# A change to a kernel

A Trainium2 kernel in raw Bass. Each change is traced through the code before it is run; then its result is given, and at the end why.

## The inputs

From the reference program:

~~~python
D_MODEL = 1024
BATCH = 1
SEQ = 256
DEPTH = 2
CHUNK = 64
N_A_LAYERS = DEPTH // 2
N_B_LAYERS = DEPTH - N_A_LAYERS
MIX_WIDTH = D_MODEL
MEM_TOKENS = 256
MEM_HEADS = 4
MEM_WIDTH = D_MODEL // 4
MEM_HEAD_DIM = MEM_WIDTH // MEM_HEADS
A_WIDTH = MIX_WIDTH - MEM_WIDTH
A_HEADS = 4
A_HEAD_DIM = A_WIDTH // A_HEADS
A_CONV = 4
B_HEAD_DIM = 64
B_HEADS = A_WIDTH // B_HEAD_DIM
B_WIDTH = B_HEADS * B_HEAD_DIM
BAND_CHUNKS = 9
BAND = BAND_CHUNKS * CHUNK
KV_PAD = BAND - CHUNK
MAX_REL = 128
REL_SIZE = MAX_REL + CHUNK
D_FF = ((8 * D_MODEL // 3 + 127) // 128) * 128
FFN_CONV = 3
A_IN = 4 * A_WIDTH + 2 * A_HEADS + MEM_WIDTH
B_IN = B_WIDTH + MEM_WIDTH
EPS = 1e-6
D_FF_2 = 2816
N_NORMS = 6
HEAD_DIM = 64
CONV_CH = 512
CONV_K = 31
SWA_HQ = 8
SWA_HKV = 2
SWA_G = SWA_HQ // SWA_HKV
WINDOW = 128
BLK = 128
FOX_H = 16
AB_IN = 2 * CONV_CH + SWA_HQ * HEAD_DIM + 2 * SWA_HKV * HEAD_DIM
AB_OUT = CONV_CH + SWA_HQ * HEAD_DIM
FOX_IN = 3 * FOX_H * HEAD_DIM + FOX_H
NEG = -1e30
def setup_inputs(seed=0):
    out = dict(first_inputs(seed))
    for name, value in second_inputs(seed + 1).items():
        if name != "x":
            out[name + "_2"] = value
    return out
def setup_inputs(seed=0):
    import zlib
    import numpy as np
    out = dict(_drawn_inputs(seed))
    spreads = {}
    factors = {'a_conv_b': 5.126, 'ffn_conv_b': 3.146, 'conv_ln_b_2': 3.628}
    for name, (base, spread) in spreads.items():
        noise = np.random.default_rng([zlib.crc32(name.encode()), seed]).standard_normal(out[name].shape)
        drawn = base * np.exp(spread * noise) if base else spread * noise
        out[name] = __import__('jax').numpy.asarray(drawn.astype(out[name].dtype))
    for name, factor in factors.items():
        out[name] = (out[name] * factor).astype(out[name].dtype)
    return out
~~~

## The kernel

This version passes the check below. Parts that the changes do not touch are left out, as marked.

~~~python
from contextlib import ExitStack
import concourse.bass as bass
from concourse import mybir
F32 = mybir.dt.float32
F32R = mybir.dt.float32r
BF16 = mybir.dt.bfloat16
ALU = mybir.AluOpType
ACT = mybir.ActivationFunctionType
AXX = mybir.AxisListType.X
P = 128
D = 1024
NCH = D // P
SEQ = 256
NTB = SEQ // P
HALF = 512
# ... lines 16 to 20 left out
STEPS = DFF // FW
LAST = STEPS - 1
# ... lines 23 to 34 left out
CONV_K = 31
# ... lines 36 to 38 left out
XW = 4 * (QUADS - 1) + SEQ
# ... lines 40 to 44 left out
NARROW = 264
GROUPS = {"M0": (0, 4, 512), "M1": (4, 4, 512), "GQ": (8, 2, NARROW), "VO0": (10, 4, 512), "VO1": (22, 4, 512),
# ... lines 47 to 81 left out
OUT = {"a": (34, [6, 7, 0, 1, 2, 3, 4, 5], 2), "band": (128, [6, 7, 0, 1, 2, 3, 4, 5], 4),
       "swa": (282, [4, 5, 6, 7, 0, 1, 2, 3], 4), "fox": (446, [0, 1, 2, 3, 4, 5, 6, 7], 4)}
EVENTS = ["a", 0, "band", 1, 2, "swa", 3, 4, "fox", 5]
EV = {name: n for n, name in enumerate(EVENTS)}
POST = 4
FINAL = EV[1]
FREED = {}
def count_releases():
    n = 0
    for name in ORDER:
        a, ns, _ = GROUPS[name]
# ... lines 93 to 108 left out
    for e, name in enumerate(EVENTS):
        slots = [OUT[name][0] + i for i in range(NCH)] if name in OUT else \
# ... lines 111 to 114 left out
        FREED[slots[-1]] = ("acc", 4 * e + 4)
# ... lines 116 to 122 left out
C_MIX, C_FFN, C_KV, C_FINAL, C_ACW, C_ACB, C_AHG = 0, 16, 32, 40, 48, 96, 108
C_NG2, C_LNG, C_LNB = 128, 224, 228
C_FCW = [256, 384]
C_FCB = [256 + 66, 384 + 66]
C_CW, C_CB = 512, 636
NORMS = {"a": (1, 1, 0, C_MIX), 0: (2, 2, 1, C_FFN), "kv": (3, 3, 2, C_KV), "band": (3, 4, 2, C_MIX + 8), "kv2": (3, 5, 2, C_KV),
# ... lines 129 to 134 stand in the diff
        n = min(left, P - at % P)
        out.append((at // P, at % P, n))
        at, left = at + n, left - n
    return out
# ... lines 139 to 146 left out
def width(kind):
    return 512 if kind.startswith("mem") else CAUSAL
def cuts(kind):
    return [(0, 256), (256, 512)] if kind.startswith("mem") else [(0, P), (P, CAUSAL)]
def build(nc, x, mem, norm_mix_g, norm_ffn_g, a_w_in, a_gate_b, a_conv_w, a_conv_b, a_head_g, a_w_out,
          kv_norm_g, w_kv, b_w_in, b_rel_bias, b_w_out, mem_w_kv, ffn_w_up, ffn_conv_w, ffn_conv_b,
# ... lines 153 to 156 left out
    with ctx:
        def sb(name, shape, dt=F32):
            return ctx.enter_context(nc.sbuf_tensor(name, shape, dt))
        def sem(name):
            return ctx.enter_context(nc.semaphore(name))
# ... lines 162 to 165 left out
        x_tok = sb("x_tok", [P, NTB, D])
        act_parts = sb("act_parts", [P, 2, NCH, SEQ], F32R)
# ... lines 168 to 185 left out
        ident = sb("ident", [P, P])
# ... lines 187 to 240 left out
        mem_tok = qk[:, 0:8, :].rearrange("p (b c) t -> p b (c t)", b=NTB)
# ... lines 242 to 263 left out
        vtok = vals[:, :].rearrange("p (b f) -> p b f", b=NTB)
        gate_t = [p_sb[:, b, 0:FW] for b in range(NTB)]
        hid_t = [p_sb[:, b, FW:2 * FW] for b in range(NTB)]
        gu_t = [p_sb[:, b, 0:2 * FW] for b in range(NTB)]
        gate_cv = [p_sb[:, b, 512:768].rearrange("p (k t) -> p k t", k=2) for b in range(NTB)]
# ... lines 269 to 274 stand in the diff
        gate_cv_all = pt_sb[:, 1, 512:1024].rearrange("p (k t) -> p k t", k=2)
        gate_act = p_sb[:, 0, 0:512].rearrange("p (k t) -> p k t", k=2)
        hid_all = p_sb[:, 0, 512:1024].rearrange("p (k t) -> p k t", k=2)
        half_sb = [p_sb[:, 1, part * HALF:(part + 1) * HALF].rearrange("p (k t) -> p k t", k=2) for part in range(2)]
        rstd2 = rstd[:, :].rearrange("p (a t) -> p a t", a=1).to_broadcast([P, 2, SEQ])
# ... lines 280 to 283 left out
        def out_whole(kind, c, part):
# ... lines 285 to 288 left out
            if kind.startswith("mem"):
# ... lines 290 to 292 left out
            return act_parts[:, part, c, :]
        def slot_size(t):
            return 4 * NARROW if t in NARROW_SLOTS else 2 * HALF
        two = [ctx.enter_context(nc.psum_tensor(f"two{j}", [P, 1024], F32)) for j in range(4)]
        bank = [two[j // 2][:, j % 2 * 512:(j % 2 + 1) * 512] for j in range(8)]
        acc = [[bank[0], bank[1]], [bank[2], bank[3]]]
# ... lines 299 to 304 left out
        pj, tb, st = bank[4:6], bank[6:8], bank[3]
# ... lines 306 to 308 left out
        place, before = {}, {}
# ... lines 310 to 315 left out
        hi_done = sem("hi_done")
        lo_done = sem("lo_done")
        w_tm = sem("w_tm")
        w_dn = sem("w_dn")
        pj_full = [sem(f"pj_full{b}") for b in range(NTB)]
# ... lines 321 to 324 left out
        xt_full = sem("xt_full")
        ah = sem("ah")
        al = sem("al")
# ... lines 328 to 352 left out
        ff_hi = [sem(f"ff_hi{b}") for b in range(NTB)]
        ff_lo = [sem(f"ff_lo{b}") for b in range(NTB)]
        ff_cp = [sem(f"ff_cp{b}") for b in range(NTB)]
        ff_cv = [sem(f"ff_cv{b}") for b in range(NTB)]
# ... lines 357 to 363 stand in the diff
        vec_const = sem("vec_const")
        par_ps = sem("par_ps")
        par_ready = sem("par_ready")
        qk_tap = sem("qk_tap")
# ... lines 368 to 430 left out
        def cols(c0, c=0, n=1):
            return par[:, c0 + c:c0 + c + n]
        @block.sync
        def _(sp):
            def slot_free(t):
                if t < RING:
                    return
                kind, n = FREED[t - RING]
# ... lines 439 to 448 stand in the diff
            def out_rows(phase, w):
                first, order, _ = OUT[phase]
                for i, c in enumerate(order):
                    slot_free(first + i)
                    sp.dma_start(raw[:, (first + i) % RING, 0:D], w[c * P:(c + 1) * P, :]).then_inc(landed[(first + i) % RING], 16)
            def ffn(f, w_gate, g0, w_up, u0, w_down, between=None):
                gv, uv = by_rows(w_gate), by_rows(w_up)
                for i in range(4):
                    t = FFN_AT[f] + i
                    slot_free(t)
                    dst = raw[:, t % RING, 0:2 * HALF].rearrange("p (k n) -> p k n", k=2)
                    sp.dma_start(dst[:, :, 0:FW], gv[:, 2 * i:2 * i + 2, g0:g0 + FW]).then_inc(landed[t % RING], 16)
                    sp.dma_start(dst[:, :, FW:2 * FW], uv[:, 2 * i:2 * i + 2, u0:u0 + FW]).then_inc(landed[t % RING], 16)
                for s in range(STEPS + 1):
                    if between and s in between:
                        between[s]()
                    if 1 <= s < STEPS:
                        for part, (v, n0) in enumerate(((gv, g0), (uv, u0))):
                            for i in range(2):
                                t = gate_slots(f, s) + 2 * part + i
                                slot_free(t)
                                sp.dma_start(raw[:, t % RING, 0:2 * HALF].rearrange("p (k n) -> p k n", k=4),
                                             v[:, 4 * i:4 * i + 4, n0 + s * FW:n0 + (s + 1) * FW]).then_inc(landed[t % RING], 16)
                    for sd in {LAST - 1: [], LAST: [LAST - 2, LAST - 1]}.get(s, [s - 1] if s else []):
                        for k in range(2):
                            t = down_slots(f, sd) + k
# ... lines 475 to 483 stand in the diff
            group("GQ", a_w_in[0], 4 * A_WIDTH)
            group("VO0", a_w_in[0], 2 * A_WIDTH)
            def part_rows(name, w, n0):
                for i in range(2):
                    t = PART_AT[name] + i
                    slot_free(t)
                    sp.dma_start(raw[:, t % RING, 0:2 * HALF].rearrange("p (k n) -> p k n", k=4),
                                 by_rows(w)[:, 4 * i:4 * i + 4, n0:n0 + SEQ]).then_inc(landed[t % RING], 16)
# ... lines 492 to 495 left out
            group("VO1", a_w_in[0], 2 * A_WIDTH + HALF)
            for name in ("AQ2", "AK2"):
                a_part_rows(name)
            sp.wait_ge(tabr_ready, 1)
            sp.dma_start(tab_dram, tabr).then_inc(tab_out, 16)
            group("VO2", a_w_in[0], 2 * A_WIDTH + 2 * HALF)
            out_rows("a", a_w_out[0])
            def spread_table(h):
                sp.wait_ge(tab_out, 16)
                sp.dma_start(bass.AP(tensor=tab_rows.tensor, offset=h * P * CAUSAL, ap=[[P * CAUSAL, 4], [CAUSAL, P], [1, CAUSAL]]),
                             bass.AP(tensor=tab_dram.tensor, offset=h * 512, ap=[[512, 4], [0, P], [1, CAUSAL]])).then_inc(tab_wide, 16)
            def load_relb(h):
                sp.wait_ge(acc_full, 4 * EV["a"] + 4)
                sp.wait_ge(tab_wide, 48)
# ... lines 510 to 527 left out
            for j in range(2):
                for i in range(4):
# ... lines 530 to 532 left out
                    for part in range(2):
                        n0 = HALF * (1 - part) + j * SEQ
                        sp.dma_start(dst[:, :, part * SEQ:(part + 1) * SEQ],
                                     gu[:, 2 * i:2 * i + 2, n0:n0 + SEQ]).then_inc(landed[t % RING], 16)
            def swap_keys():
                for b in range(NTB):
                    sp.wait_ge(t_free[b], TI["ABK"] + 1)
                sp.dma_start(kswap[0:64, :], qk[64:128, 4, :]).then_inc(kswap_in, 16)
                sp.dma_start(kswap[64:128, :], qk[0:64, 4, :]).then_inc(kswap_in, 16)
# ... lines 542 to 552 left out
            for b in range(NTB):
                for half in range(2):
                    sp.wait_ge(x_upd, 4 * EV[5] + 2 * b + half + 1)
                    sp.dma_start(out[0, b * P:(b + 1) * P, half * HALF:(half + 1) * HALF],
                                 x_tok[:, b, half * HALF:(half + 1) * HALF]).then_inc(stored, 16)
            sp.wait_ge(stored, 16 * 4)
        @block.gpsimd
        def _(pool):
            nc.gpsimd.memset(eps[:, 0:1], EPS)
            nc.gpsimd.memset(eps[:, 1:2], 4 * EPS)
            nc.gpsimd.memset(ident[:, :], 0.0).then_inc(ident_ready, 1)
# ... lines 564 to 647 left out
        def _(act):
            split = [0]
            def splits(upto):
                while split[0] <= min(upto, SLOTS - 1):
                    t = split[0]
                    act.wait_ge(landed[t % RING], LANDED[t])
                    n = slot_size(t)
                    nc.scalar.copy(w_hi[:, t % RING, 0:n], raw[:, t % RING, 0:n]).then_inc(hi_done, 1)
                    split[0] += 1
            def fetch_table(function):
                nc.scalar.activation(fetch[:, :], eps[:, 0:1], function)
            def moment_x(ni, b):
# ... lines 660 to 665 left out
                nc.scalar.activation(junk[:, :], x_tok[:, b, :], ACT.Square, accum_out=ssx[:, b:b + 1]).then_inc(sq_x, 1)
                act.wait_ge(sq_x, 2 * ni + b + 1)
                nc.scalar.activation(ssx[:, b:b + 1], ssx[:, b:b + 1], ACT.Sqrt, bias=eps[:, 0:1], scale=1.0 / D).then_inc(std_x, 1)
            def moment_h0(e, b):
                p, scale = e - POST, (1.0 if EVENTS[e] in OUT else 4.0) / D
# ... lines 671 to 673 left out
                nc.scalar.activation(junk[:, 0:HALF], acc[b][0], ACT.Square, scale=gain, accum_out=ssh[:, b, 0:1]).then_inc(sq_h, 1)
                act.wait_ge(sq_h, 4 * p + 2 * b + 1)
                nc.scalar.activation(msh[:, b:b + 1], ssh[:, b, 0:1], ACT.Identity, bias=bias, scale=scale).then_inc(sum_h, 1)
            def moment_h1(e, b):
                p, scale = e - POST, (1.0 if EVENTS[e] in OUT else 4.0) / D
                gain = 1.0 if EVENTS[e] in OUT else rx[:, b:b + 1]
                act.wait_ge(acc_full, 4 * e + 2 * b + 2)
                nc.scalar.activation(junk[:, HALF:D], acc[b][1], ACT.Square, scale=gain, accum_out=ssh[:, b, 1:2]).then_inc(sq_h, 1)
                act.wait_ge(sq_h, 4 * p + 2 * b + 2)
                act.wait_ge(sum_h, 2 * p + b + 1)
# ... lines 684 to 696 stand in the diff
                fetch_table(ACT.Sqrt)
                def second_block():
                    if e >= POST:
                        moment_h1(e, 1)
# ... lines 701 to 716 left out
            def rx_ready(key, b):
                act.wait_ge(rx_done, 2 * NORMS[key][2] + b + 1)
            def whole(name, b):
                act.wait_ge(pj_full[b], GI[name] + 1)
            def ffn(f, conv):
                first = FFN_AT[f]
                def silu(b):
                    whole(("ffn", f), b)
                    rx_ready(f, b)
                    nc.scalar.activation(gate_t[b], pj[b][:, 0:FW], ACT.Silu, scale=rx[:, b:b + 1]).then_inc(ff_ga[b], 1)
                def hid_hi(b):
                    act.wait_ge(t_full[b], TI[("ffn", f)] + 1)
                    nc.scalar.copy(hid_part(0, b, 0), tb[b][:, 0:2 * P].rearrange("p (k t) -> p k t", k=2)).then_inc(ff_hi[b], 1)
                def take(b):
# ... lines 731 to 733 left out
                    nc.scalar.copy(gu_t[b][:, FW:2 * FW], pj[b][:, FW:2 * FW]).then_inc(pj_free[b], 1)
                def conv_hid(b):
# ... lines 736 to 743 left out
                    nc.scalar.copy(hid_part(0, b, 0), hid_f[b]).then_inc(ff_hi[b], 1)
# ... lines 745 to 751 left out
                def second_half(part, f, s):
# ... lines 753 to 755 left out
                    nc.scalar.copy(half_sb[part], wide_half(part, 1)).then_inc(ff_half[part], 1)
                for s in range(1, STEPS):
# ... lines 758 to 782 left out
                    if s == LAST:
                        act.wait_ge(w_dn, FREED[down_slots(f, LAST - 2) + 1][1])
                    nc.scalar.copy(hid_whole(s, 0), hid_all).then_inc(ff_hid_hi, 1)
# ... lines 786 to 792 left out
            def turned(name, dst, b, n):
                act.wait_ge(t_full[b], TI[name] + 1)
                nc.scalar.copy(dst, tb[b][:, 0:n * P].rearrange("p (k t) -> p k t", k=n)).then_inc(t_free[b], 1)
# ... lines 796 to 812 left out
            def pt_copy(phase, n):
# ... lines 814 to 818 left out
                nc.scalar.copy(pt_sb[:, g % 2, :].rearrange("p (a n) -> p a n", a=2)[:, :, 0:w],
                               place[g][:, :].rearrange("p (a n) -> p a n", a=2)[:, :, 0:w]).then_inc(h_ptc, 1)
            def o_hi(phase, n):
                g, (kind, _, c) = PAIR0[phase] + n, PAIRS[phase][n]
                act.wait_ge(h_o, g + 1)
                nc.scalar.copy(out_whole(kind, c, 0), place[g][:, 0:SEQ]).then_inc(h_ohi, 1)
            def attention(phase, between=None):
                last = len(PAIRS[phase])
                for n in range(last + 2):
# ... lines 828 to 833 left out
                    if between:
                        between(n)
            def log_sigmoid(n, k):
                act.wait_ge(gates_z, n)
                nc.scalar.activation(lf_sb[:, :, 0:k], za_sb[:, :, 0:k], ACT.Exp, scale=-1.0).then_inc(gates_e, 1)
                act.wait_ge(gates_e, 2 * n - 1)
# ... lines 840 to 851 stand in the diff
            splits(5)
            turned("M0", mk[:, 0, :, 0:P], 0, 2)
            splits(7)
            turned("M0", mk[:, 0, :, P:SEQ], 1, 2)
# ... lines 856 to 863 left out
            def take_vo(j, b):
                name = f"VO{j}"
                whole(name, b)
                if j == 0:
                    nc.scalar.activation(vaug[:, b, 0:2, 0:A_DH], pj[b][:, 0:2 * A_DH].rearrange("p (h e) -> p h e", h=2), ACT.Copy,
                                         scale=rx[:, b:b + 1])
                    ins = nc.scalar.activation(vaug[:, b, 2, 0:P], pj[b][:, 2 * A_DH:HALF], ACT.Copy, scale=rx[:, b:b + 1])
                elif j == 1:
                    nc.scalar.activation(vaug[:, b, 2, P:A_DH], pj[b][:, 0:A_DH - P], ACT.Copy, scale=rx[:, b:b + 1])
# ... lines 873 to 877 left out
            def last_tap(name):
                act.wait_ge(fp_taken, PI[name] + 1)
                for m in range(2):
                    c = a_chunk(name) + m
                    ins = nc.scalar.activation(qk[:, c, :], raw_qk[:, m, :], ACT.Identity, bias=cols(C_ACB, c),
                                               scale=cols(C_ACW + 3 * 12, c))
# ... lines 884 to 908 left out
            nc.scalar.activation(emm[:, :, :], emm[:, :, :], ACT.Exp, scale=-1.0).then_inc(gates_em, 1)
# ... lines 910 to 945 left out
            def head_squares(stage):
# ... lines 947 to 955 left out
                nc.scalar.activation(small[:, 1, 4 * stage:4 * stage + 4], small[:, 0, 4 * stage:4 * stage + 4], ACT.Sqrt,
                                     bias=eps[:, 0:1], scale=1.0 / A_DH).then_inc(ml_std, 1)
            def heads_hi(stage):
                for b in range(NTB):
                    act.wait_ge(ml_t, 2 * stage + b + 1)
                    for c in range(3 * stage, 3 * stage + 3):
                        nc.scalar.activation(act_part(0, c, b), hm_turned(b, c), ACT.Copy, scale=cols(C_AHG, c)).then_inc(ml_yhi, 1)
# ... lines 963 to 975 left out
            def hi_chunk(key, c, b):
                nc.scalar.activation(act_part(0, c, b), acc[b][c // 4][:, c % 4 * P:(c % 4 + 1) * P], ACT.Copy,
                                     scale=cols(NORMS[key][3], c)).then_inc(ah, 1)
            def band_hi(b):
                if b == 0:
                    whole("VA", 0)
                for c in range(NCH):
                    if b and c % 4 == 0:
                        act.wait_ge(al, 16 * NORMS["kv"][1] + 8 * b + c + 4)
                    if b and c % 2 == 0:
                        act.wait_ge(w_tm, FREED[108 + c // 2][1]) if c < 6 else whole("VA", 1)
                    hi_chunk("band", c, b)
            def keys_hi(half):
                act.wait_ge(fp_full, PI["Q2"] + 1) if half else act.wait_ge(w_tm, FREED[PART_AT["Q2"]][1])
# ... lines 990 to 1046 left out
            def take_gate(j, b):
                whole(f"GU{j}", b)
                rx_ready("swa", b)
                nc.scalar.activation(conv_gate[b], pj[b][:, 0:SEQ], ACT.Sigmoid,
                                     scale=rx[:, b:b + 1]).then_inc(cv_gate[b], 1)
            def copy_stacked(c, i):
                act.wait_ge(x_full, 4 * c + 2 * i + 1)
                nc.scalar.copy(stacked(c, 2 * i), bank[2][:, 0:XW]).then_inc(x_act, 1)
# ... lines 1055 to 1057 left out
            def conv_out(c):
                act.wait_ge(cv_pe, c + 1)
                nc.scalar.activation(cv[:, c, :], bank[4 + c][:, 0:SEQ], ACT.Identity, bias=cols(C_CB, c)).then_inc(cv_pe_out, 1)
# ... lines 1061 to 1112 left out
            for c in range(CCH):
                act.wait_ge(cv_z, c + 1)
                nc.scalar.activation(sqv[:, c, :], cv[:, c, :], ACT.Silu, bias=cols(C_LNB, c),
                                     scale=cols(C_LNG, c)).then_inc(cv_silu, 1)
                act.wait_ge(cv_silu, c + 1)
                nc.scalar.copy(act_parts[:, 0, c, :], sqv[:, c, :]).then_inc(cv_hi, 1)
# ... lines 1119 to 1159 left out
        def _(dve):
# ... lines 1161 to 1166 left out
            def splits(upto):
                while split[0] <= min(upto, SLOTS - 1):
                    t = split[0]
                    dve.wait_ge(hi_done, t + 1)
                    r, n = t % RING, slot_size(t)
                    nc.vector.tensor_tensor(w_lo[:, r, 0:n], raw[:, r, 0:n], w_hi[:, r, 0:n], ALU.subtract).then_inc(lo_done, 1)
                    split[0] += 1
# ... lines 1174 to 1176 left out
            def rx_ready(key, b):
                dve.wait_ge(rx_done, 2 * NORMS[key][2] + b + 1)
            def normed_lo(key, b, halves=(0, 1)):
                idx, inst, ni, col = NORMS[key]
# ... lines 1181 to 1187 stand in the diff
                return slice(half * HALF, (half + 1) * HALF)
            def gained(e, b, half):
                p = e - POST
                if b == 0 and half == 0:
                    dve.wait_ge(gain_in, 16 * (p + 2))
                dve.wait_ge(sq_h, 4 * p + 2 * b + half + 1)
                nc.vector.scalar_tensor_tensor(out=hg[:, b, rows(half)], in0=acc[b][half],
                                               scalar=1.0 if EVENTS[e] in OUT else rx[:, b:b + 1],
                                               in1=post_g[:, rows(half)], op0=ALU.mult, op1=ALU.mult).then_inc(hg_done, 1)
            def added(e, b):
# ... lines 1198 to 1201 left out
                for half in range(2):
                    nc.vector.scalar_tensor_tensor(out=x_tok[:, b, rows(half)], in0=hg[:, b, rows(half)], scalar=rs[:, b:b + 1],
                                                   in1=x_tok[:, b, rows(half)], op0=ALU.mult, op1=ALU.add).then_inc(x_upd, 1)
            def residual(e, b):
                if e < POST:
                    for half in range(2):
                        dve.wait_ge(acc_full, 4 * e + 2 * b + half + 1)
                        nc.vector.scalar_tensor_tensor(out=x_tok[:, b, rows(half)], in0=acc[b][half],
                                                       scalar=1.0 if EVENTS[e] in OUT else rx[:, b:b + 1],
                                                       in1=x_tok[:, b, rows(half)], op0=ALU.mult, op1=ALU.add).then_inc(x_upd, 1)
# ... lines 1212 to 1245 left out
            def ffn(f, conv):
                first = FFN_AT[f]
                def gated(b):
                    dve.wait_ge(ff_ga[b], f + 1)
                    nc.vector.tensor_tensor(hid_t[b], pj[b][:, FW:2 * FW], gate_t[b], ALU.mult).then_inc(pj_free[b], 1)
                def hid_lo(b):
                    dve.wait_ge(ff_hi[b], f + 1)
                    nc.vector.tensor_tensor(hid_part(0, b, 1), tb[b][:, 0:2 * P].rearrange("p (k t) -> p k t", k=2), hid_part(0, b, 0),
                                            ALU.subtract).then_inc(t_free[b], 1)
                def conv_hid(b):
# ... lines 1256 to 1270 left out
                    nc.vector.tensor_tensor(hid_part(0, b, 1), hid_f[b], hid_part(0, b, 0), ALU.subtract).then_inc(ff_lo[b], 1)
# ... lines 1272 to 1286 left out
                for s in range(1, STEPS):
# ... lines 1288 to 1322 left out
                    nc.vector.tensor_tensor(hid_whole(s, 1), hid_all, hid_whole(s, 0), ALU.subtract).then_inc(ff_hid_lo, 1)
# ... lines 1324 to 1374 left out
            def o_lo(phase, n):
                g, (kind, _, c) = PAIR0[phase] + n, PAIRS[phase][n]
                dve.wait_ge(h_ohi, g + 1)
                nc.vector.tensor_tensor(out_whole(kind, c, 1), place[g][:, 0:SEQ], out_whole(kind, c, 0), ALU.subtract).then_inc(h_olo, 1)
            def attention(phase, between=None):
                last = len(PAIRS[phase])
                for n in range(last + 3):
# ... lines 1382 to 1387 left out
                    if between:
                        between(n)
            def gate_logits(name, key, b, lo, n, bias):
                dve.wait_ge(pj_full[b], GI[name] + 1)
                rx_ready(key, b)
                nc.vector.scalar_tensor_tensor(out=z_sb[:, b, 0:n], in0=pj[b][:, lo:lo + n], scalar=rx[:, b:b + 1], in1=bias,
# ... lines 1394 to 1400 left out
            def sigmoid_end(n, k, zcol):
                dve.wait_ge(gates_e, 2 * n)
                nc.vector.scalar_tensor_tensor(out=lf_sb[:, :, 0:k], in0=z_sb[:, :, zcol:zcol + k], scalar=0.0,
                                               in1=za_sb[:, :, 0:k], op0=ALU.min, op1=ALU.subtract).then_inc(gates_lf, 1)
            def take_mem(j, b):
# ... lines 1406 to 1418 stand in the diff
            take_mem(0, 0)
            take_mem(0, 1)
            dve.wait_ge(par_ps, 1)
            nc.vector.tensor_copy(par[:, 0:512], acc[1][0])
            dve.wait_ge(par_ps, 2)
            nc.vector.tensor_copy(par[:, 512:640], acc[1][1][:, 0:P]).then_inc(par_ready, 1)
# ... lines 1425 to 1438 left out
            def take_gq(b):
                gate_logits("GQ", "a", b, 0, GATES, gate_b[:, :])
                nc.vector.tensor_scalar(tk[:, b, 0:SEQ], pj[b][:, GATES:NARROW], rx[:, b:b + 1], None, ALU.mult).then_inc(pj_free[b], 1)
            def a_logs():
# ... lines 1443 to 1445 left out
                nc.vector.tensor_tensor(a_tok[:, :, :], z_sb[:, :, 0:4], fv, ALU.subtract).then_inc(gates_a, 1)
# ... lines 1447 to 1512 left out
            def heads_lo(stage):
                for b in range(NTB):
                    dve.wait_ge(ml_yhi, 6 * stage + 3 * b + 3)
                    for c in range(3 * stage, 3 * stage + 3):
                        nc.vector.scalar_tensor_tensor(out=act_part(1, c, b), in0=hm_turned(b, c), scalar=cols(C_AHG, c),
                                                       in1=act_part(0, c, b), op0=ALU.mult, op1=ALU.subtract).then_inc(ml_ylo, 1)
# ... lines 1519 to 1599 left out
            def lo_chunk(key, c, b):
                nc.vector.scalar_tensor_tensor(out=act_part(1, c, b), in0=acc[b][c // 4][:, c % 4 * P:(c % 4 + 1) * P],
                                               scalar=cols(NORMS[key][3], c), in1=act_part(0, c, b), op0=ALU.mult,
                                               op1=ALU.subtract).then_inc(al, 1)
            def band_lo(b):
                for c in range(NCH):
                    if c % 4 == 0:
                        dve.wait_ge(ah, 16 * NORMS["band"][1] + 8 * b + c + 4)
                    lo_chunk("band", c, b)
            def keys_lo(half):
                for b in range(NTB):
                    dve.wait_ge(ah, 16 * NORMS["kv2"][1] + 8 * half + 4 * b + 4)
# ... lines 1612 to 1618 left out
            dve.wait_ge(rstd_ps, SPREAD.index("kv") + 1)
# ... lines 1620 to 1727 left out
            for c in range(CCH):
                nc.vector.tensor_tensor(cv[:, c, :], cv[:, c, :], bank[4][:, 0:SEQ], ALU.subtract).then_inc(cv_c, 1)
# ... lines 1730 to 1733 left out
            for c in range(CCH):
                dve.wait_ge(cv_hi, c + 1)
                nc.vector.tensor_tensor(act_parts[:, 1, c, :], sqv[:, c, :], act_parts[:, 0, c, :], ALU.subtract).then_inc(cv_lo, 1)
# ... lines 1737 to 1809 left out
        def _(pe):
            def mm(dst, a, w, start, stop):
                return nc.tensor.matmul(dst, a, w, start=start, stop=stop, skip_group_check=True)
            def slot_ready(t):
                pe.wait_ge(lo_done, t + 1)
            def whole_slot(t, k):
                n = slot_size(t) // k
                return [w[:, t % RING, 0:k * n].rearrange("p (k n) -> p k n", k=k) for w in (w_hi, w_lo)]
            def project(name, b, between=None):
                a, ns, n = GROUPS[name]
                per = NCH // ns
                if GI[name]:
                    pe.wait_ge(pj_free[b], GI[name])
                for k in range(NCH):
                    t = a + k // per
                    if between and k in between:
                        for work in between[k]:
                            work()
                    if k % per == 0:
                        slot_ready(t)
                    hi, lo = whole_slot(t, per)
                    mm(pj[b][:, 0:n], act_part(0, k, b), hi[:, k % per, :], k == 0, False)
                    mm(pj[b][:, 0:n], act_part(0, k, b), lo[:, k % per, :], False, False)
                    ins = mm(pj[b][:, 0:n], act_part(1, k, b), hi[:, k % per, :], False, k == NCH - 1)
                    if b and k % per == per - 1 and k < NCH - 1:
                        ins.then_inc(w_tm, 1)
                ins.then_inc(pj_full[b], 1)
            def first_project(name, b, key, mid=None):
                a, ns, n = GROUPS[name]
                per, inst = NCH // ns, NORMS[key][1]
                if GI[name]:
                    pe.wait_ge(pj_free[b], GI[name])
                for k in range(NCH):
                    if k % per == 0:
                        slot_ready(a + k // per)
                    hi, lo = whole_slot(a + k // per, per)
                    pe.wait_ge(ah, 16 * inst + 8 * b + k + 1)
# ... lines 1847 to 1850 left out
                for k in range(NCH):
                    hi, lo = whole_slot(a + k // per, per)
                    pe.wait_ge(al, 16 * inst + 8 * b + k + 1)
                    ins = mm(pj[b][:, 0:n], act_part(1, k, b), hi[:, k % per, :], False, k == NCH - 1)
                    if b and k % per == per - 1 and k < NCH - 1:
                        ins.then_inc(w_tm, 1)
                ins.then_inc(pj_full[b], 1)
            def turn(name, b, n, src=None):
# ... lines 1859 to 1862 left out
                for c in range(n):
                    ins = nc.tensor.transpose(tb[b][:, c * P:(c + 1) * P], src[:, c * P:(c + 1) * P], ident[:, :])
                ins.then_inc(t_full[b], 1)
            def turn_x(key, b):
                idx = NORMS[key][0]
                for half in range(2):
                    if idx == 1:
                        pe.wait_ge(x_in[b], 16)
                    elif idx - 2 == FINAL:
# ... lines 1872 to 1880 stand in the diff
                    pe.wait_ge(rx_done, 2 * NORMS[key][2] + b + 1)
                    ins = nc.tensor.matmul(dst[:, b * P:(b + 1) * P], rx[:, b:b + 1].to_broadcast([P, P]), ident[:, :],
                                           start=True, stop=True, skip_group_check=True)
                ins.then_inc(rstd_ps, 1)
            def part(name, dst, i, normed=None):
                t = PART_AT[name] + i
                slot_ready(t)
                hi, lo = whole_slot(t, 4)
                for k in range(4):
                    c = 4 * i + k
                    if normed:
                        pe.wait_ge(ah, normed(c))
                        pe.wait_ge(al, normed(c))
                    for j in range(2):
                        d, w = dst[:, j * SEQ:(j + 1) * SEQ], slice(j * P, (j + 1) * P)
                        mm(d, hi[:, k, w], act_parts[:, 0, c, :], c == 0 and j == 0, False)
                        mm(d, hi[:, k, w], act_parts[:, 1, c, :], False, False)
                        ins = mm(d, lo[:, k, w], act_parts[:, 0, c, :], False, c == NCH - 1)
                ins.then_inc(fp_full if i else w_tm, 1)
            def ffn(f, conv):
                def turn_hid(b):
                    turn(("ffn", f), b, 4 if conv else 2, gu_t[b] if conv else hid_t[b])
                def gate_or_up(s, part):
# ... lines 1904 to 1914 left out
                    for i in range(2):
                        t = gate_slots(f, s) + 2 * part + i
                        slot_ready(t)
                        hi, lo = whole_slot(t, 4)
# ... lines 1919 to 1930 left out
                        ins.then_inc(gu_full if i else w_tm, 1)
                def down(s, b, halves=(0, 1)):
                    if s:
                        pe.wait_ge(ff_hid_lo, later(f, s))
                    elif conv:
                        pe.wait_ge(ff_lo[b], f + 1)
                    else:
                        pe.wait_ge(t_free[b], TI[("ffn", f)] + 1)
                    for half in halves:
                        for k in range(2):
                            t = down_slots(f, s) + k
                            slot_ready(t)
                            hi, lo = whole_slot(t, 2)
                            h_hi, h_lo = hid_part(s, b, 0)[:, k, :], hid_part(s, b, 1)[:, k, :]
                            end = s == LAST and k == 1
                            mm(acc[b][half], h_hi, hi[:, half, :], s == 0 and k == 0, False)
                            mm(acc[b][half], h_hi, lo[:, half, :], False, False)
                            ins = mm(acc[b][half], h_lo, hi[:, half, :], False, end)
                            if end:
                                ins.then_inc(acc_full, 1)
                            elif b and half:
                                ins.then_inc(w_dn, 1)
# ... lines 1953 to 1955 left out
                spread_rstd(f, acc[0][0])
# ... lines 1957 to 1960 left out
                for s in range(1, LAST - 1):
                    down(s - 1, 0)
                    down(s - 1, 1)
                    gate_or_up(s + 1, 0)
                    gate_or_up(s + 1, 1)
                gate_or_up(LAST, 0)
# ... lines 1967 to 1976 stand in the diff
                slot_ready(t)
                ready(c, b)
                hi, lo = whole_slot(t, 2)
                kind = "mem" if phase in ("a", "band") and c >= ACH else phase
                a_hi, a_lo = (out_whole(kind, c, part)[:, b * P:(b + 1) * P] for part in range(2))
                end = i == NCH - 1
                for half in halves:
                    mm(acc[b][half], a_hi, hi[:, half, :], i == 0, False)
                    mm(acc[b][half], a_hi, lo[:, half, :], False, False)
                    ins = mm(acc[b][half], a_lo, hi[:, half, :], False, end)
# ... lines 1987 to 1990 left out
            def out_end(phase, ready, b):
                for half in range(2):
                    for i in range(NCH - 2, NCH):
                        out_chunk(phase, ready, i, b, [half])
# ... lines 1995 to 2051 left out
            def attention(phase, between=None):
                last = len(PAIRS[phase])
                for n in range(last + 2):
# ... lines 2055 to 2060 left out
                    if between:
                        between(n)
            def cumulate(n, k):
                pe.wait_ge(gates_lf, n)
                nc.tensor.matmul(st[:, 64:64 + k], tri[:, 0:P], lf_sb[:, 0, 0:k], start=True, stop=True)
                nc.tensor.matmul(st[:, 64 + k:64 + 2 * k], tri[:, P:2 * P], lf_sb[:, 0, 0:k], start=True, stop=False)
                nc.tensor.matmul(st[:, 64 + k:64 + 2 * k], tri[:, 0:P], lf_sb[:, 1, 0:k], start=False, stop=True).then_inc(gates_c, 1)
            def all_taken(name, last_turn):
                for b in range(NTB):
# ... lines 2070 to 2085 stand in the diff
                if n in (3, 4):
                    ins.then_inc(par_ps, 1)
            turn("M0", 0, 2)
            project("M1", 0)
            turn("M0", 1, 2)
            turn_x("a", 0)
            project("M1", 1)
# ... lines 2093 to 2098 left out
            def a_turn():
                pe.wait_ge(gates_a, 1)
                for b in range(NTB):
                    ins = nc.tensor.transpose(st[0:A_HEADS, SEQ + b * P:SEQ + (b + 1) * P], a_tok[:, b, :], ident[:, :])
# ... lines 2103 to 2150 left out
            def a_ready(c, b):
                if c < ACH:
                    pe.wait_ge(ml_ylo, 6 * (c // 3) + 3 * b + c % 3 + 1)
            def a_out(i, b):
                out_chunk("a", a_ready, i, b)
# ... lines 2156 to 2207 left out
            project("VO2", 0)
            keys_queries(2)
            keys_queries(3)
            project("VO2", 1)
# ... lines 2212 to 2214 left out
            a_out(0, 0)
            a_out(1, 0)
            pe.wait_ge(ml_h, 2)
            a_out(0, 1)
            turn_heads(0)
            a_out(1, 1)
# ... lines 2221 to 2230 stand in the diff
            def band_normed(c):
                return 16 * NORMS["band"][1] + NCH + c + 1
            def keys_normed(c):
                return 16 * NORMS["kv2"][1] + 8 * (c // 4) + 4 + c % 4 + 1
# ... lines 2235 to 2244 left out
            turn_x("kv", 0)
            first_project("VA", 0, "kv", lambda: turn_x("kv", 1))
            first_project("VA", 1, "kv")
            spread_rstd("kv", bank[6])
# ... lines 2249 to 2315 left out
            def stack(c, i):
# ... lines 2317 to 2319 left out
                for g in range(2):
                    if m:
                        pe.wait_ge(x_dve if g else x_act, m)
                    for b in range(NTB):
                        for r in range(4):
                            lo, hi = (0, CONV_K + P - r) if b == 0 else (CONV_K + P - r, XW)
# ... lines 2326 to 2497 left out
~~~

## The check

Each version is built for the chip and then run in the instruction-level simulator with its race detector on. The run must end, and the outputs must be finite and agree with the reference within bounds. A version can fail by a data race, a semaphore race, a deadlock, NaN or inf, wrong values, a read of memory that it has not written, or a refusal by the build. The simulator fills memory that was never written with NaN and refuses most reads of bytes that still belong to an earlier tile.

## Change 1, to the kernel above

~~~diff
--- before.py
+++ after.py
@@ -129,6 +129,10 @@
          1: (4, 6, 3, C_FFN + 8), 2: (5, 7, 5, C_NG2), "swa": (6, 8, 6, C_NG2 + 16), 3: (7, 9, 7, C_NG2 + 32),
          4: (8, 10, 8, C_NG2 + 48), "fox": (9, 11, 9, C_NG2 + 64), 5: (10, 12, 10, C_NG2 + 80)}
 N_FINAL = 4
+def ahead(idx):
+    return idx > 1 and idx != NORMS["kv"][0]
+def turned_before(idx):
+    return 4 * idx + sum(ahead(i) for i in range(idx))
 def a_head_rows(h):
     at, left, out = h * A_DH, A_DH, []
     while left:
@@ -269,6 +273,10 @@
         gate_f = [p_sb[:, b, 768:1024].rearrange("p (k t) -> p k t", k=2) for b in range(NTB)]
         hid_f = [pt_sb[:, b, 0:FW].rearrange("p (k t) -> p k t", k=2) for b in range(NTB)]
         conv_gate = [cv[:, 2 + b, :] for b in range(NTB)]
+        def x_turned(idx, b, c):
+            if ahead(idx) and b == 0 and c == 0:
+                return bank[6][:, 0:P]
+            return acc[b][c // 4][:, c % 4 * P:(c % 4 + 1) * P]
         def act_part(part, c, b):
             return act_parts[:, part, c, b * P:(b + 1) * P]
         gate_all = pt_sb[:, 0, 512:1024].rearrange("p (k t) -> p k t", k=2)
@@ -357,7 +365,7 @@
         ident_ready = sem("ident_ready")
         prow_clear = sem("prow_clear")
         params_in = sem("params_in")
-        mem_in = [sem(f"mem_in{b}") for b in range(NTB)]
+        mem_in = [sem("mem_in0_left"), sem("mem_in0_right"), sem("mem_in1")]
         x_in = [sem(f"x_in{b}") for b in range(NTB)]
         small_in = sem("small_in")
         consts = sem("consts")
@@ -439,10 +447,10 @@
                 sp.wait_ge({"tm": w_tm, "pj": pj_full[1], "gu": gu_full, "fp": fp_full, "dn": w_dn, "acc": acc_full}[kind], n)
             def by_rows(w):
                 return w.rearrange("(k p) n -> p k n", p=P)
-            def group(name, w, n0):
+            def group(name, w, n0, some=None):
                 a, ns, n = GROUPS[name]
                 k, v = NCH // ns, by_rows(w)
-                for i in range(ns):
+                for i in some or range(ns):
                     slot_free(a + i)
                     sp.dma_start(raw[:, (a + i) % RING, 0:k * n].rearrange("p (k n) -> p k n", k=k),
                                  v[:, i * k:(i + 1) * k, n0:n0 + n]).then_inc(landed[(a + i) % RING], 16)
@@ -475,9 +483,12 @@
                             slot_free(t)
                             c = 2 * sd + k
                             sp.dma_start(raw[:, t % RING, 0:D], w_down[c * P:(c + 1) * P, :]).then_inc(landed[t % RING], 16)
-            for b in range(NTB):
-                sp.dma_start(mem_tok[:, b, :], mem[0, b * P:(b + 1) * P, :]).then_inc(mem_in[b], 16)
-            group("M0", mem_w_kv[0], 0)
+            for half in range(2):
+                sp.dma_start(mem_tok[:, 0, half * HALF:(half + 1) * HALF],
+                             mem[0, 0:P, half * HALF:(half + 1) * HALF]).then_inc(mem_in[half], 16)
+            group("M0", mem_w_kv[0], 0, [0, 1])
+            sp.dma_start(mem_tok[:, 1, :], mem[0, P:2 * P, :]).then_inc(mem_in[2], 16)
+            group("M0", mem_w_kv[0], 0, [2, 3])
             for b in range(NTB):
                 sp.dma_start(x_tok[:, b, :], x[0, b * P:(b + 1) * P, :]).then_inc(x_in[b], 16)
             group("M1", mem_w_kv[1], 0)
@@ -684,13 +695,14 @@
                 nc.scalar.activation(msh[:, b:b + 1], ssh[:, b, 1:2], ACT.Sqrt, bias=msh[:, b:b + 1], scale=scale).then_inc(std_h, 1)
             def normed_hi(key, b, between=None):
                 idx, inst, ni, col = NORMS[key]
-                for half in range(2):
-                    act.wait_ge(xt_full, 4 * idx + 2 * b + half + 1)
-                    for c in range(4 * half, 4 * half + 4):
-                        if between and c == 6:
-                            between()
-                        nc.scalar.activation(act_part(0, c, b), acc[b][half][:, c % 4 * P:(c % 4 + 1) * P], ACT.Copy,
-                                             scale=cols(col, c)).then_inc(ah, 1)
+                for c in range(NCH):
+                    if c == 0 and b == 0 and ahead(idx):
+                        act.wait_ge(xt_full, turned_before(idx) + 1)
+                    elif c % 4 == 0 or c == 1:
+                        act.wait_ge(xt_full, turned_before(idx) + ahead(idx) + 2 * b + c // 4 + 1)
+                    if between and c == 6:
+                        between()
+                    nc.scalar.activation(act_part(0, c, b), x_turned(idx, b, c), ACT.Copy, scale=cols(col, c)).then_inc(ah, 1)
             def arrive(e, key, table):
                 first = OUT[EVENTS[e]][0] + NCH if EVENTS[e] in OUT else FFN_AT[EVENTS[e]] + 6 * STEPS
                 ni = NORMS[key][2]
@@ -840,12 +852,17 @@
                 nc.scalar.activation(za_sb[:, :, 0:k], lf_sb[:, :, 0:k], ACT.Ln, bias=1.0).then_inc(gates_e, 1)
             act.wait_ge(ident_ready, 1)
             fetch_table(ACT.Sqrt)
-            for b in range(NTB):
-                for half in range(2):
-                    act.wait_ge(xt_full, 2 * b + half + 1)
-                    nc.scalar.copy(act_parts[:, 0, 4 * half:4 * half + 4, b * P:(b + 1) * P],
-                                   acc[b][half].rearrange("p (k t) -> p k t", k=4)).then_inc(ah, 4)
-                splits(2 * b + 1)
+            def mem_hi(b, half):
+                act.wait_ge(xt_full, 2 * b + half + 1)
+                nc.scalar.copy(act_parts[:, 0, 4 * half:4 * half + 4, b * P:(b + 1) * P],
+                               acc[b][half].rearrange("p (k t) -> p k t", k=4)).then_inc(ah, 4)
+            mem_hi(0, 0)
+            splits(0)
+            mem_hi(0, 1)
+            splits(1)
+            mem_hi(1, 0)
+            mem_hi(1, 1)
+            splits(3)
             for b in range(NTB):
                 moment_x(0, b)
             fetch_table(ACT.Exp)
@@ -1181,7 +1198,7 @@
                 for half in halves:
                     dve.wait_ge(ah, 16 * inst + 8 * b + 4 * half + 4)
                     for c in range(4 * half, 4 * half + 4):
-                        nc.vector.scalar_tensor_tensor(out=act_part(1, c, b), in0=acc[b][half][:, c % 4 * P:(c % 4 + 1) * P],
+                        nc.vector.scalar_tensor_tensor(out=act_part(1, c, b), in0=x_turned(idx, b, c),
                                                        scalar=cols(col, c), in1=act_part(0, c, b), op0=ALU.mult,
                                                        op1=ALU.subtract).then_inc(al, 1)
             def rows(half):
@@ -1406,13 +1423,18 @@
                 dve.wait_ge(pj_full[b], GI[f"M{j}"] + 1)
                 nc.vector.tensor_copy(tk[:, b, 0:SEQ], pj[b][:, 0:SEQ])
                 nc.vector.tensor_copy(mv[:, j, b, :], pj[b][:, SEQ:HALF]).then_inc(pj_free[b], 1)
-            for b in range(NTB):
-                for half in range(2):
-                    dve.wait_ge(ah, 8 * b + 4 * half + 4)
-                    nc.vector.tensor_tensor(act_parts[:, 1, 4 * half:4 * half + 4, b * P:(b + 1) * P],
-                                            acc[b][half].rearrange("p (k t) -> p k t", k=4),
-                                            act_parts[:, 0, 4 * half:4 * half + 4, b * P:(b + 1) * P], ALU.subtract).then_inc(al, 4)
-                splits(2 * b + 1)
+            def mem_lo(b, half):
+                dve.wait_ge(ah, 8 * b + 4 * half + 4)
+                nc.vector.tensor_tensor(act_parts[:, 1, 4 * half:4 * half + 4, b * P:(b + 1) * P],
+                                        acc[b][half].rearrange("p (k t) -> p k t", k=4),
+                                        act_parts[:, 0, 4 * half:4 * half + 4, b * P:(b + 1) * P], ALU.subtract).then_inc(al, 4)
+            mem_lo(0, 0)
+            splits(0)
+            mem_lo(0, 1)
+            splits(1)
+            mem_lo(1, 0)
+            mem_lo(1, 1)
+            splits(3)
             for b in range(NTB):
                 root_x(0, b)
             splits(5)
@@ -1872,9 +1894,10 @@
                         pe.wait_ge(x_fin, 2 * b + half + 1)
                     else:
                         pe.wait_ge(x_upd, 4 * (idx - 2) + 2 * b + half + 1)
-                    for c in range(4):
-                        ins = nc.tensor.transpose(acc[b][half][:, c * P:(c + 1) * P],
-                                                  x_tok[:, b, (4 * half + c) * P:(4 * half + c + 1) * P], ident[:, :])
+                    for c in range(4 * half, 4 * half + 4):
+                        ins = nc.tensor.transpose(x_turned(idx, b, c), x_tok[:, b, c * P:(c + 1) * P], ident[:, :])
+                        if c == 0 and b == 0 and ahead(idx):
+                            ins.then_inc(xt_full, 1)
                     ins.then_inc(xt_full, 1)
             def spread_rstd(key, dst):
                 for b in range(NTB):
@@ -1967,10 +1990,11 @@
                 gate_or_up(LAST, 1)
                 down(LAST - 2, 0)
                 down(LAST - 2, 1)
-                for b in range(NTB):
-                    for half in range(2):
-                        down(LAST - 1, b, [half])
-                        down(LAST, b, [half])
+                down(LAST - 1, 0)
+                down(LAST, 0)
+                for half in range(2):
+                    down(LAST - 1, 1, [half])
+                    down(LAST, 1, [half])
             def out_chunk(phase, ready, i, b, halves=(0, 1)):
                 first, order, _ = OUT[phase]
                 c, t = order[i], first + i
@@ -2070,16 +2094,38 @@
                     pe.wait_ge(pj_free[b], GI[name] + 1)
                     pe.wait_ge(t_free[b], TI[last_turn] + 1)
             pe.wait_ge(ident_ready, 2)
-            for b in range(NTB):
-                pe.wait_ge(mem_in[b], 16)
-                for half in range(2):
-                    for c in range(4):
-                        ins = nc.tensor.transpose(acc[b][half][:, c * P:(c + 1) * P],
-                                                  mem_tok[:, b, (4 * half + c) * P:(4 * half + c + 1) * P], ident[:, :])
-                    ins.then_inc(xt_full, 1)
-            for b in range(NTB):
-                pe.wait_ge(al, 8 * b + 8)
-                project("M0", b)
+            def turn_mem(b, half):
+                pe.wait_ge(mem_in[2] if b else mem_in[half], 16)
+                for c in range(4):
+                    ins = nc.tensor.transpose(acc[b][half][:, c * P:(c + 1) * P],
+                                              mem_tok[:, b, (4 * half + c) * P:(4 * half + c + 1) * P], ident[:, :])
+                ins.then_inc(xt_full, 1)
+            def first_slot(b, i):
+                a, ns, n = GROUPS["M0"]
+                per = NCH // ns
+                hi, lo = whole_slot(a + i, per)
+                pe.wait_ge(hi_done, a + i + 1)
+                pe.wait_ge(al, 8 * b + (4 if i < 2 else 8))
+                for k in range(per):
+                    c = per * i + k
+                    mm(pj[b], act_part(0, c, b), hi[:, k, :], c == 0, False)
+                    mm(pj[b], act_part(1, c, b), hi[:, k, :], False, False)
+                slot_ready(a + i)
+                for k in range(per):
+                    c = per * i + k
+                    ins = mm(pj[b], act_part(0, c, b), lo[:, k, :], False, c == NCH - 1)
+                if i == ns - 1:
+                    ins.then_inc(pj_full[b], 1)
+                elif b:
+                    ins.then_inc(w_tm, 1)
+            turn_mem(0, 0)
+            turn_mem(0, 1)
+            first_slot(0, 0)
+            turn_mem(1, 0)
+            turn_mem(1, 1)
+            first_slot(0, 1)
+            for b, i in ((1, 0), (1, 1), (0, 2), (1, 2), (0, 3), (1, 3)):
+                first_slot(b, i)
             pe.wait_ge(params_in, 16 * 16)
             for n in range(PARAM_TILES):
                 ins = nc.tensor.transpose(acc[1][n // 4][:, n % 4 * P:(n % 4 + 1) * P], prow[:, n, :], ident[:, :])
@@ -2221,10 +2267,12 @@
             for i in range(2, 4):
                 a_out(i, 0)
             turn_heads(1)
+            a_out(4, 0)
+            a_out(2, 1)
+            a_out(3, 1)
+            a_out(5, 0)
+            out_end("a", a_ready, 0)
             for i in range(4, NCH - 2):
-                a_out(i, 0)
-            out_end("a", a_ready, 0)
-            for i in range(2, NCH - 2):
                 a_out(i, 1)
             out_end("a", a_ready, 1)
             ffn(0, True)
~~~

### Trace

1. Hunks in order.
- `ahead(idx)` and `turned_before(idx)` are added; they count `xt_full` increments.
- `x_turned` sends chunk (b=0, c=0) to `bank[6][:, 0:P]` when `ahead(idx)`.
- `mem_in` becomes three semaphores.
- `group` takes `some`.
- SP loads `mem` block 0 in halves, M0 slots 0-1, block 1, slots 2-3.
- `normed_hi` has new `xt_full` waits and reads `x_turned`.
- ACT start: `mem_hi` interleaved with `splits`.
- `normed_lo` reads `x_turned`.
- DVE start: `mem_lo` interleaved with `splits`.
- `turn_x` writes `x_turned` and adds one `xt_full` increment.
- FFN tail: order of `down` for b=0.
- PE start: `turn_mem` and `first_slot` replace `project("M0", b)`.
- "a" output chunks are reordered.

2. Counts of `xt_full`. The mem transposes are idx 0 (values 1-4), "a" is idx 1 (5-8); neither is ahead. Key 0 (idx 2) is ahead: `turned_before(2)` = 8, so the early increment gives 9, b0 halves give 10, 11, b1 gives 12, 13. In `normed_hi`, c=0, b=0 waits 9; c=1 waits 8+1+0+0+1 = 10; c=4 waits 11; b=1 waits 12, 12, 13. "kv" (idx 3) is not ahead: `turned_before(3)` = 13, waits 14-17, and `hi_chunk`/`lo_chunk` still read `acc`, where idx 3 still lands. Key 1 (idx 4): 16+1 = 17, early value 18. Key 5 (idx 10): 40 + six aheads (2,4,5,6,7,8,9 is seven) = 47; producer: 4+4+5+4 = 17 after idx 3, plus 5 for each of idx 4-9 = 47. These agree. Only PE increments `xt_full`. Other `xt_full` waits, if any, lie in lines left out.

3. What was the old hand-over of bank 0? PE transposed four chunks into `acc[0][0]`, incremented once, and ACT read after all four. Now chunk 0 goes to bank 6, ACT reads bank 6 after value 9 while PE writes chunks 1-3 into bank 0; ACT reads bank 0 only at c=1 after value 10. The Trainium skill's page "PSUM — Partial Sum Buffer" says two engines on one bank and quadrant at once collide even on disjoint columns; here the banks differ, so that pairing is closed.

4. DVE against ACT on bank 6. `normed_lo` waits `ah >= 16*inst + 8*b + 4*half + 4`, which follows ACT's completed c=0..3 reads. DVE reads bank 6 and bank 0 while ACT is on bank 1. No shared bank.

5. Is PE's new write to bank 6 ordered after earlier readers? `tb = bank[6:8]`, so bank 6 is `tb[0]`, also `two[3]`. `turn_x` waits only on `x_upd` (or `x_fin`), incremented by DVE after `acc_full`. After an FFN, the last printed `tb[0]` readers are `take`/`hid_hi` on ACT and `hid_lo` on DVE at step 0; `down(0, 0)` waits `t_free[0]` or `ff_lo[0]` behind them, so PE is past them. Later steps use `wide_half`, whose banks are left out; their reads feed `ff_hid_lo`, which `down(LAST, ...)` waits on before `acc_full`. After an attention phase, `place[g]` is read by `o_hi`, `o_lo`, and the out projection needs those results before `acc_full`. The printed lines close this direction.

6. Is the next PE write to bank 6 ordered after the new ACT and DVE reads? After `turn_x(key, 0)` of an ahead key PE runs `first_project`. `first_project` waits `pe.wait_ge(al, 16 * inst + 8 * b + k + 1)`; at k=0, b=0 that is DVE's completed read of bank 6, which itself followed ACT's. `turn(("ffn", f), 0, ...)` into `tb[0]` needs `gu_t`/`hid_t` built from `pj_full[0]`, after that wait. `spread_rstd("kv", bank[6])` belongs to idx 3, which is not ahead. Which `spread_rstd` destinations the "swa" and "fox" phases use is left out.

7. DMA halves. Each of the three loads has its own semaphore, waited at 16: `turn_mem(0, half)` waits `mem_in[half]` and reads columns `(4*half+c)*P`, within `half*HALF..`. `turn_mem(1, ·)` waits `mem_in[2]`. Slots 0-3 are below `RING`, so `slot_free` returns; each still gets one DMA on `landed[t]`. `some or range(ns)` is non-empty in both calls.

8. `first_slot` data waits. M0 has ns=4, n=512, per=2; slot i covers chunks 2i, 2i+1. For i<2 chunks 0-3 need `al >= 8b+4`; for i≥2, `al >= 8b+8`. DVE's `mem_lo` adds 4 in order (0,0), (0,1), (1,0), (1,1): 4, 8, 12, 16. `al` follows `ah`, so both parts are written. `w_hi` is read after `hi_done >= t+1`, `w_lo` after `lo_done >= t+1`. ACT's `splits` increments `hi_done` in slot order. `pj[b]` is 512 fp32 columns, one bank. All reads are covered.

9. Accumulation. `pj[0]` is bank 4 and `pj[1]` bank 5, so interleaved groups do not clear each other's bits. `start` is true only at c=0's first matmul, in `first_slot(b, 0)`, the first write of each bank; `stop` at c=7 in the last. The transposes in between write banks 2, 3. All three products per chunk remain.

10. Deadlock at the start? PE: turn_mem(0,0), (0,1) give 1, 2. ACT: `mem_hi(0,0)`, `splits(0)`, `mem_hi(0,1)`, `splits(1)`, then waits `xt_full >= 3`. DVE: `mem_lo(0,0)`, `splits(0)` give `al` 4, `lo_done` 1. PE's `first_slot(0,0)` needs exactly these and proceeds to turn_mem(1,·). ACT then gives `ah` 12, 16 and `hi_done` 4; DVE gives `lo_done` 2, `al` 12, 16, `lo_done` 4. Every later wait is met.

11. Releases. Old `project("M0", 1)` incremented `w_tm` after slots 0, 1, 2 and `pj_full[1]` last. New: (1,0), (1,1), (1,2) give three `w_tm`, (1,3) gives `pj_full[1]`. Each (1,i) is issued after (0,i). The Trainium skill's page "TensorE: Matmul & The Clock Gate" states matmuls complete in program order, so the slot is free of both blocks. The parameter transposes into `acc[1]` come after `al >= 16` in (1,2), the wait the old code had.

12. FFN tail. `down(LAST-1, 0)` has no `end` and b=0, so no increment; `down(LAST, 0)` increments `acc_full` for half 0 then half 1, as before. Half 0's last write precedes half 1's; after `acc_full` for bank 0, `down(LAST, 0)` writes only bank 1. b=1 is unchanged, so `w_dn` keeps its order. Each half still starts at s=0.

13. "a" output. Block 0 gets i=0,1,2,3,4,5, then 6,7; block 1 gets 0,1,2,3,4,5,6,7. Each b=1 chunk follows its b=0 chunk, and b=1 order is unchanged, so slot releases keep their sequence, only earlier. `a_out(2,1)` has c=0 and waits `ml_ylo >= 4`; `heads_lo(0)` gives 6 from stage-0 turns already issued. `a_out(5,0)` has c=3, waits 7, after `turn_heads(1)`. `hm_turned`'s bank is left out, but `acc[1]` was already open from `a_out(0,1)`.

14. Weighing. No printed line shows a fault; counts, waits and accumulation groups close. The riskiest new access is the transpose into `bank[6][:, 0:P]`, closed backwards by the `x_upd` wait behind `acc_full` and forwards by `pe.wait_ge(al, 16 * inst + 8 * b + k + 1)`. The remaining risk is a bank-6 race in omitted phases. The forecast is a pass.

Verdict before the run: it passes the check (chance of passing: 77 in 100).

### Result

The version passed the check.

## Why change 1 passed

A near version failed with a data race:

~~~text
PsumBankConflict: PSUM bank conflict (core 0): Activation READ(two0) and the earlier PE WRITE(two0) both use PSUM bank 0, partitions 0-31, and nothing orders them: the earlier instruction is PE instruction #101 and engine Activation is only synchronized with PE instructions through #99.
Prior Instruction I-7534 :  PE Matmult out=[dt.float32@two0_set+384:[[1024, 128], [1, 128]]] in=[dt.float32@ident_set:[[128, 128], [1, 128]], dt.float32@x_tok_set+384:[[2048, 128], [1, 128]]] start_tensor_calc=True stop_tensor_calc=True is_transpose=True tile_size=(128, 128) tile_position=(0, 0)  update:S[xt_full]++1
[cut]
~~~

From that version to this one (the hunks that bear on the fault; one other is left out):

~~~diff
--- before.py
+++ after.py
@@ -130,4 +130,8 @@
          4: (8, 10, 8, C_NG2 + 48), "fox": (9, 11, 9, C_NG2 + 64), 5: (10, 12, 10, C_NG2 + 80)}
 N_FINAL = 4
+def ahead(idx):
+    return idx > 1 and idx != NORMS["kv"][0]
+def turned_before(idx):
+    return 4 * idx + sum(ahead(i) for i in range(idx))
 def a_head_rows(h):
     at, left, out = h * A_DH, A_DH, []
@@ -270,4 +274,8 @@
         hid_f = [pt_sb[:, b, 0:FW].rearrange("p (k t) -> p k t", k=2) for b in range(NTB)]
         conv_gate = [cv[:, 2 + b, :] for b in range(NTB)]
+        def x_turned(idx, b, c):
+            if ahead(idx) and b == 0 and c == 0:
+                return bank[6][:, 0:P]
+            return acc[b][c // 4][:, c % 4 * P:(c % 4 + 1) * P]
         def act_part(part, c, b):
             return act_parts[:, part, c, b * P:(b + 1) * P]
@@ -688,12 +696,12 @@
             def normed_hi(key, b, between=None):
                 idx, inst, ni, col = NORMS[key]
-                for half in range(2):
-                    for c in range(4 * half, 4 * half + 4):
-                        if c % 2 == 0:
-                            act.wait_ge(xt_full, 4 + 8 * (idx - 1) + 4 * b + c // 2 + 1)
-                        if between and c == 6:
-                            between()
-                        nc.scalar.activation(act_part(0, c, b), acc[b][half][:, c % 4 * P:(c % 4 + 1) * P], ACT.Copy,
-                                             scale=cols(col, c)).then_inc(ah, 1)
+                for c in range(NCH):
+                    if c == 0 and b == 0 and ahead(idx):
+                        act.wait_ge(xt_full, turned_before(idx) + 1)
+                    elif c % 4 == 0 or c == 1:
+                        act.wait_ge(xt_full, turned_before(idx) + ahead(idx) + 2 * b + c // 4 + 1)
+                    if between and c == 6:
+                        between()
+                    nc.scalar.activation(act_part(0, c, b), x_turned(idx, b, c), ACT.Copy, scale=cols(col, c)).then_inc(ah, 1)
             def arrive(e, key, table):
                 first = OUT[EVENTS[e]][0] + NCH if EVENTS[e] in OUT else FFN_AT[EVENTS[e]] + 6 * STEPS
@@ -1887,9 +1895,9 @@
                     else:
                         pe.wait_ge(x_upd, 4 * (idx - 2) + 2 * b + half + 1)
-                    for c in range(4):
-                        ins = nc.tensor.transpose(acc[b][half][:, c * P:(c + 1) * P],
-                                                  x_tok[:, b, (4 * half + c) * P:(4 * half + c + 1) * P], ident[:, :])
-                        if c % 2:
+                    for c in range(4 * half, 4 * half + 4):
+                        ins = nc.tensor.transpose(x_turned(idx, b, c), x_tok[:, b, c * P:(c + 1) * P], ident[:, :])
+                        if c == 0 and b == 0 and ahead(idx):
                             ins.then_inc(xt_full, 1)
+                    ins.then_inc(xt_full, 1)
             def spread_rstd(key, dst):
                 for b in range(NTB):
~~~

The change holds because ACT never reads a PSUM bank that PE is still writing. The rule comes from the Trainium skill's page "PSUM — Partial Sum Buffer": two engines on one bank and quadrant collide even on disjoint columns, so the guard goes by bank.

The near version broke it. Its `turn_x` incremented `xt_full` under `if c % 2:`, after chunks 1 and 3, and `normed_hi` waited under `if c % 2 == 0:`. ACT therefore read chunk 0 of `acc[0][0]` after PE instruction #99, while chunks 2 and 3 were still going into bank 0. The message names #101, I-7534, writing `two0_set+384`, which is chunk 3.

In this version the early increment covers only the chunk that `x_turned` sends to `bank[6][:, 0:P]`. Bank 0 is read only behind `elif c % 4 == 0 or c == 1:`, whose value is the increment on the half's last transpose: 10 for key 0, after the early 9. For "a" and "kv", which are not ahead, the whole half is awaited as in the passing kernel. With five parameter tiles, the printed PE work before `turn_x("a", 0)` is 16 + 48 + 5 + 2 + 24 + 2 = 97 instructions, so #98 to #101 are its first four transposes, and this whole-half wait is what removes the reported conflict.

Where an ahead key goes through `first_project`, `pe.wait_ge(al, 16 * inst + 8 * b + k + 1)` closes the reuse of bank 6; the printed calls are only for "kv", and the calls for the ahead keys are left out. The simulator pass settles nothing about a chip run, which is not run.

The trace in hindsight. Step 3 decided it: it set ACT's early read of bank 6 against PE's writes to bank 0, whereas in the near version the early read and those writes both fell in bank 0. Step 2 says "six aheads", but the listed indices 2, 4, 5, 6, 7, 8, 9 are seven; the total 40 + 7 = 47 is right. Step 5 lists `take` among the printed readers of `tb[0]`, but its printed line reads `pj[b]`; the printed FFN readers of `tb[0]` are `hid_hi` and `hid_lo`.

Steps 5 and 6 rested on left-out lines (`wide_half`, `place`, the `spread_rstd` destinations), step 13 on the bank of `hm_turned` and the release lines of `out_chunk`, and step 2 on other `xt_full` waits. The pass settles these doubts for the simulated run.

To carry over. When a change signals a PSUM reader earlier, check that the increment it waits on follows the last PE write into that bank, not only into the columns read. If the early piece moves to another bank, check that bank's earlier readers and its next writer.
